# A change to a kernel

A Trainium2 kernel in raw Bass. Each change is traced through the code before it is run; then its result is given, and at the end why.

## The inputs

From the reference program:

~~~python
D_MODEL = 1024
BATCH = 1
SEQ = 512
DEPTH = 1
N_MIXERS = 2
N_ATTN_LAYERS = (DEPTH + N_MIXERS - 1) // N_MIXERS
N_FOURIER_LAYERS = DEPTH // N_MIXERS
N_DIFF_HEADS = 8
DIFF_HEAD_DIM = D_MODEL // N_DIFF_HEADS // 2
DIFF_V_DIM = 2 * DIFF_HEAD_DIM
Q_BLOCK = 128
N_FOURIER_GROUPS = 4
FOURIER_GROUP_DIM = D_MODEL // N_FOURIER_GROUPS
N_EXPERT_GROUPS = 4
EXPERTS_PER_GROUP = 4
N_EXPERTS = N_EXPERT_GROUPS * EXPERTS_PER_GROUP
EXPERT_TOP_K = 2
D_EXPERT = D_MODEL // 2
N_ADA = 6
ADA_INIT_SCALE = 0.5
EPS = 1e-6
DEPTH_2 = 2
N_ATTN_HEADS = 8
HEAD_DIM = D_MODEL // 16
ATTN_DIM = N_ATTN_HEADS * HEAD_DIM
FORGET_BIAS_MEAN = 3.0
POOL_WINDOWS = (2, 4, 8, 16)
N_POOL_GROUPS = len(POOL_WINDOWS)
POOL_GROUP_DIM = D_MODEL // 8
POOL_DIM = N_POOL_GROUPS * POOL_GROUP_DIM
EVEN_IN_DIM = 3 * ATTN_DIM + N_ATTN_HEADS + POOL_DIM
EVEN_MIX_DIM = ATTN_DIM + POOL_DIM
CONV_DIM = D_MODEL
CONV_WIDTH = 31
D_FF = 2816
FFN_CONV_WIDTH = 3
N_EVEN = (DEPTH_2 + 1) // 2
def setup_inputs(seed=0):
    out = dict(first_inputs(seed))
    for name, value in second_inputs(seed + 1).items():
        if name != "x":
            out[name + "_2"] = value
    return out
def setup_inputs(seed=0):
    import zlib
    import numpy as np
    out = dict(_drawn_inputs(seed))
    spreads = {}
    factors = {'norm_mix': 5.969,
     'norm_ffn': 4.306,
     'attn_lam_q1': 200.0,
     'attn_lam_k1': 53.16,
     'attn_lam_q2': 8.0,
     'attn_lam_k2': 8.0,
     'attn_subln': 6.316,
     'router_group_b': 8.0,
     'router_expert_b': 8.0,
     'even_q_norm_g_2': 6.118,
     'even_k_norm_g_2': 4.964,
     'odd_dw_b_2': 3.254,
     'odd_ln_b_2': 6.627,
     'ffn_conv_b_2': 3.172}
    for name, (base, spread) in spreads.items():
        noise = np.random.default_rng([zlib.crc32(name.encode()), seed]).standard_normal(out[name].shape)
        drawn = base * np.exp(spread * noise) if base else spread * noise
        out[name] = __import__('jax').numpy.asarray(drawn.astype(out[name].dtype))
    for name, factor in factors.items():
        out[name] = (out[name] * factor).astype(out[name].dtype)
    return out
~~~

## The kernel

This version passes the check below. Parts that the changes do not touch are left out, as marked.

~~~python
from contextlib import ExitStack
import concourse.bass as bass
from concourse import mybir
F32 = mybir.dt.float32
F32R = mybir.dt.float32r
I32 = mybir.dt.int32
U32 = mybir.dt.uint32
ALU = mybir.AluOpType
ACT = mybir.ActivationFunctionType
AX = mybir.AxisListType
P = 128
T = 512
NT = T // P
D = 1024
KC = D // P
H = 8
DH = 64
NE = 16
# ... lines 19 to 28 left out
PARTS_M = 6
# ... lines 30 to 41 left out
LAST_FIRST = [KC - 1, KC - 2] + list(range(KC - 2))
# ... lines 43 to 74 left out
CONST = Cols([("eps", 1), ("eps2", 1), ("one", 1), ("pick", NT * P), ("ident", P), ("upto", P), ("before", P), ("dist", 2 * T - P), ("causal", P),
# ... lines 76 to 82 left out
class Stream:
    def __init__(self, sem, name, src, raw, hi, lo, loaded=None, before=0):
        self.src, self.raw, self.hi, self.lo = src, raw, hi, lo
        self.loaded = [sem(f"{name}_loaded{s}") for s in range(SLOTS)] if loaded is None else loaded
        self.before = before
# ... lines 88 to 90 left out
    def load(self, sp, i, c, src_i=None):
        s = c % SLOTS
        j = i if src_i is None else src_i
# ... lines 94 to 101 left out
    def split_lo(self, dve, i, c):
        s = c % SLOTS
        dve.wait_ge(self.hi_done, i * SLOTS + (c + 1))
        dve.tensor_tensor(self.lo[:, s, :], self.raw[:, s, :], self.hi[:, s, :].bitcast(F32),
                          ALU.subtract).then_inc(self.lo_done, 1)
# ... lines 107 to 125 left out
        loaded, before = self.loaded[c % RING]
# ... lines 127 to 129 left out
    def split_lo(self, dve, base, c):
        dve.wait_ge(self.hi_done, base + (c + 1))
        dve.tensor_tensor(self.lo[c % PARTS_M], self.ring[:, c % RING], self.hi[c % PARTS_M].bitcast(F32),
                          ALU.subtract).then_inc(self.lo_done, 1)
# ... lines 134 to 139 left out
def build(nc, a, out):
    ctx = ExitStack()
    with ctx:
# ... lines 143 to 244 left out
        with ExitStack() as st:
# ... lines 246 to 250 left out
            y_tok = sb("y_tok", [P, 2, NT, D], stack=st)
# ... lines 252 to 295 left out
        ps = ctx.enter_context(nc.psum_tensor("ps", [P, 8, T], F32))
# ... lines 297 to 320 left out
        def C(name, i=0, w=None):
            s = CONST[name]
            return const[:, s] if w is None else const[:, s.start + i:s.start + i + w]
        def PR(name, i=0, w=None):
            s = PARAM[name]
            return param[:, s] if w is None else param[:, s.start + i:s.start + i + w]
# ... lines 327 to 338 left out
        sm = ExpertStream(sem, a["w_m"], ring, [w_hi[:, s] for s in range(SLOTS)] + [m_hi[:, s] for s in range(PARTS_M - SLOTS)],
                          [w_lo[:, s] for s in range(SLOTS)] + [m_lo[:, s] for s in range(PARTS_M - SLOTS)],
                          [(loaded, 16 * A_GROUPS) for loaded in sa.loaded] + [(in_x, 16), (in_const, 16),
                           (in_x1, 16), (in_param, 48)] + [(landed, 16) for landed in in_ada[SLOTS:]])
        ones_done, cond_done = sems("ones_done cond_done")
        ada_step, mod_done, rb_copied = sems("ada_step mod_done rb_copied")
        late_done = sem("late_done")
        x_new, sq_done, sq_free = sems("x_new sq_done sq_free")
        std_done, rstd_done, rms_step, rb_done = sems("std_done rstd_done rms_step rb_done")
        t_done, hhi_done, hlo_done = sems("t_done hhi_done hlo_done")
        acc_free, v_mm, v_out = sems("acc_free v_mm v_out")
        lam_step, lam_mm, lam_e = sems("lam_step lam_mm lam_e")
        hd_ready, s_ready, s_free, nm_ready, exp_ready = sems("hd_ready s_ready s_free nm_ready exp_ready")
        r_ready, c_ready, a_ready = sems("r_ready c_ready a_ready")
        tr_ready, pt_ready, o_ready, o_copied, o_squared = sems("tr_ready pt_ready o_ready o_copied o_squared")
        o_std_done, o_r_done, o_scaled, o_tr = sems("o_std_done o_r_done o_scaled o_tr")
        h_turned, h_tok_done, shift_done, h_stored, router_mm = sems("h_turned h_tok_done shift_done h_stored router_mm")
        wr_step, bias_mm, gain_diag_done, shift_in, std_split = sems("wr_step bias_mm gain_diag_done shift_in std_split")
        route, route_sel, route_exp, rounds_done = sems("route route_sel route_exp rounds_done")
        onehot_done, slots_done, slot_idx, iota_done, idx_ready = sems("onehot_done slots_done slot_idx iota_done idx_ready")
        first_turned, first_hi, first_lo = lam_mm, bias_mm, wr_step
        rows_known, std_hi_done, row_parts = route, shift_in, gain_diag_done
        ROW_STEPS = 5
        e_turned, e_hi_done, e_lo_done = sems("e_turned e_hi_done e_lo_done")
        silu_done, hid_done, hid_turned, hid_hi_done, hid_lo_done = sems(
# ... lines 364 to 370 stand in the diff
        wf_hi_done, f_mm, f_copied = lam_e, v_mm, cond_done
        wf_done = sem("wf_done")
        f_step, f_exp = sems("f_step f_exp")
        negc_done, glu_zero = ones_done, rb_copied
        sel_done = sem("sel_done")
        c_stored, c_spread = in_c, y_loaded
        win_step, mix_step, mixed_done, pool_mm = sems("win_step mix_step mixed_done pool_mm")
        g_ck, g_nck, g_s, g_free, g_nm, g_exp, g_r, g_p = sems(
            "g_ck g_nck g_s g_free g_nm g_exp g_r g_p")
        g_tr, g_pt, g_o, g_hi, g_lo = sems("g_tr g_pt g_o g_hi g_lo")
        tap0, tap1, conv_done, silu2, gv_done, ghi_done, glo_done, down_done = sems(
            "tap0 tap1 conv_done silu2 gv_done ghi_done glo_done down_done")
        z_done, r_kept_done = sems("z_done r_kept_done")
        pe_taps = sem("pe_taps")
        taps_in, blocks_done = w2_in, sel_done
        m_spread, d_squared, m_rows, d_new = g_tr, g_pt, g_nm, g_exp
        shifted_in = [sem(f"shifted_in{p}") for p in range(2)]
        sig_done, glu_done, dve_tap, prod_done, part_step, part_done, centred, ln_silu = sems(
            "sig_done glu_done dve_tap prod_done part_step part_done centred ln_silu")
        def shifted_rows(p, g, first, sets):
            n = SHIFTS * (sets - 1) + T
            rows = glu[32 * g:32 * (g + 1), p, first:first + n]
# ... lines 393 to 395 left out
        def _(sp):
# ... lines 397 to 435 left out
            for c in range(8):
                sm.load(sp, 0, 0, c)
            for t in range(NT):
                store_tokens(t)
            for c in range(8, RING):
                sm.load(sp, 0, 0, c)
            sp.wait_ge(rounds_done, 1)
            n_rounds = sp.value_load(rounds[0:1, 0:1], min_val=1, max_val=NT)
            with sp.Fori(1, n_rounds * NE) as n:
                e = n & (NE - 1)
                sp.lower_val(e)
                for c in range(RING):
                    sm.load(sp, n * 12, e, c)
            sp.wait_ge(y_free, n_rounds * NE)
            for t in range(NT):
                for choice in range(2):
                    row = choice * T + t * P
                    sp.dma_start(y_tok[:, choice, t], y_dram[row:row + P]).then_inc(y_loaded[t], 16)
# ... lines 454 to 496 left out
            for n, m in enumerate(LAST_FIRST):
# ... lines 498 to 501 left out
        def _(act):
            norm = [0]
            def rms_square(n, j, k, ready=None, src=x, sem=x_new):
                if j == 0:
                    sqrt_table()
                if ready is not None:
# ... lines 508 to 510 left out
            def squares_of_both(ready):
                for j, k in enumerate(LAST_FIRST):
# ... lines 513 to 523 left out
            def split_and_square(stream, i, c0, blocks, n, ready, done=0, behind=None, gain=None):
                for c in range(KC + 1):
                    if done <= c < blocks:
                        stream.split_hi(act, i, c0 + c + AHEAD)
                    if c:
                        if gain is not None:
                            gained_hi(c - 1, gain, ready)
                        rms_square(n, c - 1, c - 1, ready)
                    if behind is not None and c in behind:
                        behind[c]()
            def rms_std(n):
                act.wait_ge(sq_free, 4 + KC * (n + 1))
                act.activation(std, ps[:, sum_bank(n), 0:P], ACT.Sqrt, bias=C("eps"), scale=1.0 / D).then_inc(std_done, 1)
            def hi_parts(at, bias=None, after={}):
                for k in range(KC):
                    act.wait_ge(t_done, at + k + 1)
                    if bias is None:
# ... lines 541 to 564 left out
            def stage_bias(h):
                if h >= 2:
                    act.wait_ge(s_free, NT * (h - 1))
                act.activation(hd_bias[:, h % 2], C("dist"), ACT.Copy, scale=C("slope", h, 1)).then_inc(hd_ready, 1)
# ... lines 569 to 605 left out
            def root_of_o(h0, h1):
                act.wait_ge(o_squared, NT * h1)
                act.activation(o_std[:, :, h0:h1], o_ssq[:, :, h0:h1], ACT.Sqrt, bias=C("eps"), scale=1.0 / P)\
# ... lines 609 to 650 left out
            def gain_diagonals():
                act.wait_ge(mod_done, KC + 1)
                for k in range(KC):
                    act.activation(gain_diag[k], C("ident"), ACT.Copy, scale=scale2[:, k:k + 1]).then_inc(gain_diag_done, 1)
            def shift_by_chunks():
# ... lines 656 to 658 left out
                act.activation(e_hi[:], by_chunks, ACT.Copy).then_inc(shift_done, 1)
                act.activation(shift_rows[:].rearrange("q (k p) -> q k p", k=KC), by_chunks, ACT.Copy, scale=shift_lo_row)\
                   .then_inc(shift_done, 1)
# ... lines 662 to 666 left out
            act.sem_inc(std_split, NT)
            act.activation(scrap[:, 1:2], ones[:, 0:1], ACT.Exp)
            act.sem_inc(silu_done, 1)
            act.sem_inc(y_evicted, 1)
            act.wait_ge(rstd_done, 2)
            for t in range(NT):
# ... lines 673 to 675 left out
                if t < 2:
                    act.wait_ge(route_sel, t + 1)
                    act.activation((r44[:, 1], r4[:, 9])[t], (r44[:, 0], r4[:, 8])[t], ACT.Exp).then_inc(route_exp, 1)
            act.wait_ge(rounds_done, 1)
            n_rounds = act.value_load(rounds[0:1, 0:1], min_val=1, max_val=NT)
# ... lines 681 to 683 left out
            def gate_silu(base, c, n):
                sm.multiplied(act, base, c)
                act.wait_ge(hid_done, n + 1)
                act.activation(e_silu[:], ps[:, 2], ACT.Silu).then_inc(silu_done, 1)
            def hidden_hi(n, dst=None):
                act.wait_ge(hid_turned, n + 2)
                act.activation((hid_hi[:] if dst is None else dst).rearrange("p f c -> p (f c)"), ps[:, 4], ACT.Copy)\
                   .then_inc(hid_hi_done, 1)
            def evict_y(base, c, n, s, bank=5):
                sm.multiplied(act, base, c)
                act.wait_ge(y_free, n + 1)
                act.activation(e_y[s][:].rearrange("p (b c) -> p b c", b=2), ps[:, bank:bank + 2], ACT.Copy).then_inc(y_evicted, 1)
            def expert_act(r, e, s):
# ... lines 697 to 699 left out
                for c in range(8, 20):
                    if not last or c + AHEAD_M < 24:
                        sm.split_hi(act, base, lap, c + AHEAD_M)
                    if c == 12:
                        hidden_hi(n - 1)
                    if c == 13:
                        gate_silu(base, 11, n)
                    if c == 16 and not last:
                        expert_tokens_hi(n + 1)
                    if c == 18 and last:
                        hidden_hi(n, e_hi[:, 0:FEC])
                evict_y(base, 19, n - 1, 1 - s)
                if last:
                    act.wait_ge(y_evicted, n + 1)
                    act.activation(late_hi[0], e_y[0][:], ACT.Copy).then_inc(late_hi_done, 1)
            with act.Fori(0, n_rounds) as r:
                base, lap = r * (12 * NE), r * NE
                act.wait_ge(late_hi_done, r + NT)
                for c in range(AHEAD_M):
                    sm.split_hi(act, base, lap, c)
                    if c == 1:
                        act.wait_ge(first_turned, r + 2)
                        act.activation(e0_hi[:, 0:KC // 2].rearrange("p k c -> p (k c)"), ps[:, FIRST], ACT.Copy).then_inc(first_hi, 1)
                act.wait_ge(e_turned, r * NE + 3)
                act.activation(e0_hi[:, KC // 2:].rearrange("p k c -> p (k c)"), ps[:, FIRST + 1], ACT.Copy).then_inc(e_hi_done, 1)
                for c in range(8):
# ... lines 726 to 731 stand in the diff
                    expert_act(r, m * 2 + 2, 0)
                expert_act(r, NE - 1, 1)
                evict_y(base, 12 * NE - 1, r * NE + (NE - 1), 1, 0)
            act.wait_ge(y_evicted, n_rounds * NE + 1)
            act.activation(late_hi[1], e_y[1][:], ACT.Copy).then_inc(late_hi_done, 1)
            sqrt_table()
            sb_.split_hi(act, 0, 0)
            squares_of_both(KC)
            act.wait_ge(rms_step, 2)
            act.activation(std, rms_t[:, 0], ACT.Sqrt, bias=C("eps2"), scale=1.0 / D).then_inc(std_done, 1)
            act.activation(rms_t[:, 1], ps[:, SSQ, 0:P], ACT.Sqrt, bias=C("eps"), scale=1.0 / D).then_inc(std_done, 1)
            act.sem_inc(sq_done, KC)
            act.wait_ge(w2_in, 32)
            act.activation(wf_hi[:], w_f[:], ACT.Copy).then_inc(wf_hi_done, 1)
            sb_.split_hi(act, 0, 1)
            hi_parts(2 * KC, after={2: 2, 5: 3})
            for c in range(Q2, Q2 + 3):
                sb_.split_hi(act, 0, c)
            act.wait_ge(f_mm, V_MM + 1)
            act.activation(negc[0:H], ps[0:H, 4], ACT.Copy).then_inc(f_copied, 1)
            sb_.multiplied(act, 0, SLOTS - 1)
            for t in range(NT):
# ... lines 754 to 761 left out
            def ln_qk(i, key):
                act.wait_ge(b_ms, 2 * i + key + 1)
                bank = SSQ if i else 2 + key
                act.activation(sq2[:, key], ps[:, bank], ACT.Ln, bias=C("eps")).then_inc(b_ln, 1)
# ... lines 766 to 875 left out
            rms_squares(5, ready=4 * KC, order=LAST_FIRST)
# ... lines 877 to 920 left out
            act.activation(std, d_var, ACT.Sqrt, bias=C("eps")).then_inc(std_done, 1)
# ... lines 922 to 930 left out
        def _(pe):
            def rms_sum(n, k, src=None):
                pe.wait_ge(sq_done, KC * n + k + 1)
                sum_of(tmp[:, k % 4] if src is None else src[:, k], 0, k == 0, k == KC - 1, bank=sum_bank(n))
            def sum_of(sq, at, first, end, by=None, bank=SSQ, free=True):
                for t in range(NT):
                    last = pe.matmul(ps[32 * t:32 * (t + 1), bank, at:at + P], ones[:, 0:32] if by is None else by, sq[:, t * P:(t + 1) * P],
                                     start=first, stop=end, skip_group_check=True, tile_position=(0, 32 * t))
# ... lines 939 to 947 left out
            def spread(rows, bank, done=rb_done):
                for t in range(NT):
                    last = pe.matmul(ps[:, bank, t * P:(t + 1) * P], C("pick", t * P, P), rows, start=True, stop=True,
                                     skip_group_check=True)
                last.then_inc(done, 1)
            def unread(n, bank=2):
                for _ in range(n):
                    pe.matmul(ps[:, bank], C("ident"), const[:, 0:T], start=True, stop=True, skip_group_check=True)
# ... lines 956 to 966 left out
            def product(dst, w, k, first, last, src_hi=None, src_lo=None):
                hi, lo = w
                a_hi = h_hi[:, k] if src_hi is None else src_hi
                a_lo = h_lo[:, k] if src_lo is None else src_lo
                pe.matmul(dst, hi, a_hi, start=first, stop=False, skip_group_check=True)
                pe.matmul(dst, hi, a_lo, start=False, stop=False, skip_group_check=True)
                return pe.matmul(dst, lo, a_hi, start=False, stop=last, skip_group_check=True)
            def two_products(i, c, banks, at=None, stream=sb_, between=None, src=None):
                stream.ready(pe, i, c + 1)
                for k in range(KC):
                    if between is not None:
                        between(k)
                    if at is not None and at(k) is not None:
                        parts_made(k, at(k))
                    for n in range(2):
                        last = product(ps[:, banks + n], stream.parts(c + n, k), k, k == 0, k == KC - 1,
                                       *(() if src is None else (src[0][:, k], src[1][:, k])))
                        if k == KC - 1:
                            last.then_inc(stream.used, 1)
            def product_t(dst, w, k, t, first, last):
                hi, lo = w
                tok = slice(t * P, (t + 1) * P)
                pe.matmul(dst, h_hi[:, k, tok], hi, start=first, stop=False, skip_group_check=True)
                pe.matmul(dst, h_lo[:, k, tok], hi, start=False, stop=False, skip_group_check=True)
                return pe.matmul(dst, h_hi[:, k, tok], lo, start=False, stop=last, skip_group_check=True)
# ... lines 992 to 1017 left out
            def scores(g):
# ... lines 1019 to 1023 left out
                for half in range(2):
                    d = slice(half * DH, (half + 1) * DH)
                    last = pe.matmul(ps[:, s_bank(g) + half], hd_qk[d, h % 2, 0, q * P:(q + 1) * P], hd_qk[d, h % 2, 1, :],
                                     start=True, stop=True, skip_group_check=True)
                last.then_inc(s_ready, 1)
            def turn(g):
# ... lines 1030 to 1032 left out
                for k in range(NT):
                    last = pe.transpose(ps[:, 4, k * P:(k + 1) * P], at_p[:, g % 2 * 2, k * P:(k + 1) * P],
                                        C("ident"))
                last.then_inc(tr_ready, 1)
            def values(g):
# ... lines 1038 to 1041 left out
                for k in range(NT):
                    last = pe.matmul(ps[:, 5 + g % 2, 0:P], at_pt[:, g % 2, k], v[:, k, h * P:(h + 1) * P],
                                     start=(k == 0), stop=(k == NT - 1), skip_group_check=True)
                last.then_inc(o_ready, 1)
            def turn_o(h):
# ... lines 1047 to 1051 left out
                for t in range(NT):
                    last = pe.transpose(ps[:, o_bank(h), t * P:(t + 1) * P], o[:, t, h * P:(h + 1) * P], C("ident"))
# ... lines 1054 to 1062 left out
            def logits(k):
                for t in range(NT):
                    last = pe.matmul(ps[:, RB, t * (NG + NE):(t + 1) * (NG + NE)], x[:, k, t * P:(t + 1) * P], w_r[:, k],
                                     start=(k == 0 and t == 0), stop=(k == KC - 1), skip_group_check=True)
# ... lines 1067 to 1072 left out
            def turn_scaled(k, t):
                return pe.matmul(ps[:, turned_at(t) + k // 4, k % 4 * P:(k % 4 + 1) * P], x[:, k, t * P:(t + 1) * P],
                                 gain_diag[k], start=(k % 4 == 0), stop=False, skip_group_check=True)
# ... lines 1076 to 1079 left out
            pe.wait_ge(lam_step, 2)
            pe.matmul(ps[:, RB, LAM_AT:LAM_AT + 2], ones[0:DH, :], lam_prod[0:DH, :], start=True, stop=True,
                      skip_group_check=True).then_inc(lam_mm, 1)
# ... lines 1083 to 1114 left out
            for m in range(2, KC):
# ... lines 1116 to 1118 left out
                for k in range(KC):
                    last = product(ps[:, p_bank(m)], sa.parts(m, k), k, k == 0, k == KC - 1)
                    if m == 2 and k == 0:
                        pe.wait_ge(wr_step, 2)
                        pe.matmul(ps[:, 0, 0:NG + NE], ones[:], wr_sum, start=True, stop=True, skip_group_check=True)\
# ... lines 1124 to 1150 left out
            pe.matmul(ps[:, SSQ, R_AT:R_AT + NT], std, C("pick").rearrange("p (t c) -> p t c", t=NT)[:, :, 0], start=True,
                      stop=True, skip_group_check=True).then_inc(rb_done, 1)
# ... lines 1153 to 1155 left out
            def add_shift(t):
                rows = slice(32 * t, 32 * (t + 1))
                for b in range(2):
                    last = pe.matmul(ps[:, turned_at(t) + b], std_parts[rows, 1], e_lo[rows, b * NT:(b + 1) * NT], start=False,
                                     stop=True, skip_group_check=True)
# ... lines 1161 to 1169 left out
            pe.wait_ge(route_sel, 3)
            pe.matmul(ps[:, RB, 0:NT * NE], C("before"), r16[:, 0], start=True, stop=False, skip_group_check=True)
            for d in range(1, NT + 1):
                last = pe.matmul(ps[:, RB, d * NE:(NT + 1) * NE], ones[:], r16[:, 0, 0:NT + 1 - d], start=False,
                                 stop=(d == NT), skip_group_check=True)
# ... lines 1175 to 1179 left out
            def slots_of(made):
                pe.wait_ge(onehot_done, made)
                for b in range(2 * NT):
                    last = pe.matmul(ps[:, SSQ, 0:NE * FIELDS], onehot[:, b // NT, b % NT],
                                     tok_table[:, b].rearrange("p e f -> p (e f)"), start=(b == 0), stop=(b == 2 * NT - 1),
                                     skip_group_check=True)
                last.then_inc(slots_done, 1)
            def turn_tokens(pair, n, s):
                pe.wait_ge(fetched[s], pair * 16 + 16)
                pe.wait_ge(e_lo_done, n + 1)
                for k in range(KC):
                    last = pe.transpose(ps[:, k // 4, k % 4 * P:(k % 4 + 1) * P], e_x[s][:, k * P:(k + 1) * P], C("ident"))
                last.then_inc(e_turned, 1)
            def gather_first(r):
                n = r * NE
                pe.wait_ge(onehot_done, r * 3 + 1)
                pe.wait_ge(y_evicted, n + 1)
                for b in range(2):
                    for t in range(NT):
                        if b == 0:
                            pe.wait_ge(h_tok_done, max(t + 1, 3))
                        for j in range(KC // 2):
                            k = b * (KC // 2) + j
                            last = pe.matmul(ps[:, FIRST + b, j * P:(j + 1) * P], h_tok[:, t, k * P:(k + 1) * P], first_of[:, t].bitcast(F32),
                                             start=(t == 0 and j == 0), stop=(t == NT - 1), skip_group_check=True)
                    last.then_inc(e_turned if b else first_turned, 1)
                    if b == 0:
                        slots_of(r * 3 + 3)
# ... lines 1208 to 1214 stand in the diff
                    sm.ready(pe, base, c0 + b)
                    for j in range(2):
                        hi, lo = sm.parts(c0 + b, j, FE)
                        k = 2 * b + j
                        pe.matmul(ps[:, bank], x_hi[:, k], hi, start=(k == 0), stop=False, skip_group_check=True)
                        pe.matmul(ps[:, bank], x_lo[:, k], hi, start=False, stop=False, skip_group_check=True)
                        last = pe.matmul(ps[:, bank], x_hi[:, k], lo, start=False, stop=(k == KC - 1), skip_group_check=True)
                    last.then_inc(sm.used, 1)
            def turn_hidden(n):
                pe.wait_ge(hid_done, n + 2)
                pe.wait_ge(hid_lo_done, n + 1)
                for f in range(FEC):
                    last = pe.transpose(ps[:, 4, f * P:(f + 1) * P], e_hid[:, f * P:(f + 1) * P], C("ident"))
                last.then_inc(hid_turned, 1)
            def expert_down(base, c0, n, bank=5, src=None, turned_in=None):
                s_hi, s_lo = src or (hid_hi, hid_lo)
                pe.wait_ge(hid_lo_done, n + 2)
                if src is None:
                    pe.wait_ge(y_evicted, n + 1)
                for f in range(FEC):
                    if f == turned_in:
                        turn_hidden(n + 1)
                    sm.ready(pe, base, c0 + f)
                    for half in range(2):
                        hi, lo = sm.parts(c0 + f, half, T)
                        dst = ps[:, bank + half]
                        pe.matmul(dst, s_hi[:, f], hi, start=(f == 0), stop=False, skip_group_check=True)
                        pe.matmul(dst, s_lo[:, f], hi, start=False, stop=False, skip_group_check=True)
                        last = pe.matmul(dst, s_hi[:, f], lo, start=False, stop=(f == FEC - 1), skip_group_check=True)
                    last.then_inc(sm.used, 1)
# ... lines 1245 to 1254 left out
                expert_down(base, 16, n - 1, turned_in=2 if isinstance(e, int) else None)
            pe.sem_inc(sm.used, PARTS_M)
            pe.sem_inc(e_turned, 2)
            pe.sem_inc(hid_turned, 1)
            pe.wait_ge(rounds_done, 1)
            n_rounds = pe.value_load(rounds[0:1, 0:1], min_val=1, max_val=NT)
            with pe.Fori(0, n_rounds) as r:
                n = r * NE
                gather_first(r)
                pe.wait_ge(first_lo, r + 5)
                pe.wait_ge(silu_done, n + 1)
                expert_in(r * (12 * NE), 0, 2, n + 2, (e0_hi, e0_lo))
                pe.wait_ge(hid_done, n + 1)
                expert_in(r * (12 * NE), 4, 3, None, (e0_hi, e0_lo), lambda: turn_tokens(r * (NE // 2), n + 1, 1))
                with pe.Fori(0, NE // 2 - 1) as m:
                    pe.wait_ge(e_lo_done, r * NE + m * 2 + 3)
                    expert_pe(r, m * 2 + 1, r * (NE // 2 - 1) + m, 1)
                    pe.wait_ge(e_lo_done, r * NE + m * 2 + 4)
                    expert_pe(r, m * 2 + 2, r * (NE // 2) + m + 1, 0)
                pe.wait_ge(e_lo_done, r * NE + (NE + 1))
                expert_pe(r, NE - 1, 0, 1)
# ... lines 1276 to 1287 stand in the diff
                    for part in (late_hi, late_lo):
                        last = pe.matmul(ps[:, k], part[j][:, k * P:(k + 1) * P], onehot[:, j].rearrange("p t c -> p (t c)"),
                                         start=False, stop=(j == LATE - 1 and part is late_lo), skip_group_check=True)
                last.then_inc(y_turned, 1)
            pe.wait_ge(x_new, KC + 2)
            for j, k in enumerate(LAST_FIRST):
                pe.wait_ge(sq_done, 2 * KC + j + 1)
                sum_of(tmp[:, j % 4], 0, j == 0, j == KC - 1)
                sum_of(tmp[:, j % 4], P, False, j == KC - 1, gain_sq[:, k])
            unread(2)
            pe.wait_ge(rstd_done, 3)
            spread(rstd, RB)
            unread(2)
            pe.wait_ge(wf_done, 1)
            for c in range(SLOTS):
                sb_.ready(pe, 0, c)
                for k in (2 * c, 2 * c + 1):
                    parts_made(k, 2 * KC)
                    for t in range(NT):
                        last = product_t(ps[:, t], sb_.parts(c, k % 2, T), k, t, k == 0, k == KC - 1)
                    gates = product(ps[0:H, 4], (wf_hi[:, k], wf_lo[:, k]), k, k == 0, k == KC - 1)
                last.then_inc(sb_.used, 1)
# ... lines 1310 to 1342 left out
            def mean_square(i, key):
# ... lines 1344 to 1351 left out
                pe.matmul(ps[:, bank], C("pair"), sq2[:, key], start=True, stop=True, skip_group_check=True).then_inc(b_ms, 1)
            def turn_logits():
                pe.wait_ge(f_copied, 1 + 1)
                for t in range(NT):
                    last = pe.transpose(ps[:, RB, t * H:(t + 1) * H], negc[0:H, t * P:(t + 1) * P],
                                        const[0:H, CONST["ident"].start:CONST["ident"].start + H])
                last.then_inc(f_mm, 1)
            def running_sum():
                pe.wait_ge(f_step, 4)
                first = True
                for t in range(NT):
                    for j in range(t + 1):
                        last = pe.matmul(ps[:, RB, (NT + t) * H:(NT + t + 1) * H], C("upto") if j == t else ones[:],
                                         fl[:, 4, j * H:(j + 1) * H], start=first, stop=(j == t), skip_group_check=True)
                        first = False
                last.then_inc(f_mm, 1)
            def turn_sum():
                pe.wait_ge(f_step, 5)
                for t in range(NT):
                    last = pe.transpose(ps[0:H, RB, t * P:(t + 1) * P], cq[:, t], C("ident"))
                last.then_inc(f_mm, 1)
            def first_neg_c():
                pe.wait_ge(negc_done, 1 + 1)
                pe.wait_ge(sel_done, 1)
                pe.matmul(ps[:, 0], sel[0:H, 0], negc[0:H], start=True, stop=True, skip_group_check=True).then_inc(g_ck, 1)
            def pooled(g):
# ... lines 1378 to 1382 left out
                pe.matmul(ps[:, SSQ], w_pool[:, g], win[:, g, 16:], start=True, stop=True, skip_group_check=True)\
                  .then_inc(pool_mm, 1)
            def g_scores(both):
# ... lines 1386 to 1392 left out
                for j in range(2):
                    d = slice(j * DH, (j + 1) * DH)
                    pe.matmul(ps[:, 2 * j, 0:(q + 1) * P], qk2[d, i % 2, 0, q * P:(q + 1) * P], qk2[d, i % 2, 1, 0:(q + 1) * P],
                              start=True, stop=False, skip_group_check=True)
                for j in range(2):
                    pe.matmul(ps[:, 2 * j, q * P:(q + 1) * P], C("ident"), C("causal"), start=False, stop=True,
                              skip_group_check=True).then_inc(g_s, 1)
            def g_turn(g):
# ... lines 1401 to 1403 left out
                for k in range(head_step(g)[2] + 1):
                    last = pe.transpose(ps[:, 4, k * P:(k + 1) * P], tmp[:, g % 4, k * P:(k + 1) * P], C("ident"))
                last.then_inc(g_tr, 1)
            def g_values(both):
# ... lines 1408 to 1411 left out
                for k in range(q + 1):
                    for j in range(2):
                        last = pe.matmul(ps[j * DH:(j + 1) * DH, RB, 0:P], v2[:, k, i * P + j * DH:i * P + (j + 1) * DH], pt2[:, j, k],
                                         start=(k == 0), stop=(k == q), skip_group_check=True, tile_position=(0, j * DH))
# ... lines 1416 to 1492 left out
            def ffn_pe(f, n, h_at, i0, c0):
# ... lines 1494 to 1508 left out
                two_products(i0, c0, 0, lambda k: h_at, between=statistics)
# ... lines 1510 to 1527 left out
                def down(i, c, k, first, last_k):
                    sb_.ready(pe, i, c)
                    for m in LAST_FIRST:
                        last = product(ps[:, m], sb_.parts(c, m), None, first, last_k, gv_hi[:, k], gv_lo[:, k])
                        if last_k and m != LAST_FIRST[-1]:
# ... lines 1533 to 1545 left out
            def taps(it, p, last=False):
# ... lines 1547 to 1552 left out
                for n in range(sets):
                    for g in range(GROUPS):
                        done = pe.matmul(ps[32 * g:32 * (g + 1), 4 + p], blocks[:, at + (g * sets + n)],
                                         shifted[:, p, g, SHIFTS * n:SHIFTS * n + T], start=(n == 0), stop=(n == sets - 1),
                                         skip_group_check=True, tile_position=(0, 32 * g))
# ... lines 1558 to 1597 left out
        def _(dve):
# ... lines 1599 to 1601 left out
            def normalise(h_at, gain, bias=None, after={}):
# ... lines 1603 to 1605 left out
                def lo(k):
                    dve.wait_ge(hhi_done, h_at + k + 1)
                    if bias is None:
# ... lines 1609 to 1624 left out
            for n in range(2):
                dve.tensor_tensor(lam_prod[0:DH, n:n + 1], PR("lam", 2 * n, 1)[0:DH], PR("lam", 2 * n + 1, 1)[0:DH],
                                  ALU.mult).then_inc(lam_step, 1)
            dve.tensor_scalar(subln[:], PR("subln"), 1.0 - LAM_INIT, None, ALU.mult).then_inc(lam_step, 1)
# ... lines 1629 to 1661 left out
            dve.tensor_tensor(neg_lam[:, 0:1], lam_exp[:, 1:2], lam_exp[:, 0:1], ALU.subtract).then_inc(lam_step, 1)
            dve.wait_ge(lam_step, 4)
            dve.tensor_scalar(neg_lam[:, 1:2], neg_lam[:, 0:1], LAM_INIT, None, ALU.subtract).then_inc(lam_step, 1)
            dve.wait_ge(lam_step, 5)
# ... lines 1666 to 1759 left out
            link(dve.tensor_reduce(out=row_kind[:, 0:4], in_=C("ident").rearrange("p (t c) -> p c t", t=NT)[:, 0:4], axis=AX.X,
# ... lines 1761 to 1797 left out
            dve.wait_ge(shift_done, 2)
# ... lines 1799 to 1803 left out
            dve.sem_inc(sm.lo_done, RING)
# ... lines 1805 to 1808 left out
            pri = over(C("pri"), 1, T4)
# ... lines 1810 to 1816 left out
            for n in range(3):
                link(dve.tensor_copy(numbers[:, n // 2, n % 2], C("tok")))
            link(dve.tensor_scalar(numbers[:, 1, 1], C("tok"), float(T), None, ALU.add))
            for j in range(LATE):
                link(dve.tensor_scalar(dst_late[:, j:j + 1], C("tok")[:, 0:1], FAR, float(2 * T + j), ALU.mult, ALU.add))
            dve.tensor_scalar(iota_r[:], C("iota"), 1.0, None, ALU.add).then_inc(iota_done, 1)
# ... lines 1823 to 1842 left out
            pri_all = over(C("pri"), 1, [P, NT * NG, 4])
# ... lines 1844 to 1867 left out
            dve.tensor_tensor(r44[:, 0], group_lg, over(group_top, 2, T4), ALU.subtract).then_inc(route_sel, 1)
# ... lines 1869 to 1881 left out
            dve.tensor_reduce(out=r4[:, 8], in_=r44[:, 7], axis=AX.X, op=ALU.add).then_inc(route_sel, 1)
# ... lines 1883 to 1885 left out
            dve.tensor_tensor(r16[:, 0], r16[:, 1], r16[:, 2], ALU.add).then_inc(route_sel, 1)
# ... lines 1887 to 1926 left out
                   .then_inc(e_lo_done, 1)
            def hidden_lo(n, hi=hid_hi[:], lo=hid_lo[:]):
                dve.wait_ge(hid_hi_done, n + 1)
                dve.tensor_tensor(lo.rearrange("p f c -> p (f c)"), ps[:, 4], hi.bitcast(F32).rearrange("p f c -> p (f c)"),
                                  ALU.subtract).then_inc(hid_lo_done, 1)
            def hidden(base, c, n, e):
                dve.wait_ge(silu_done, n + 2)
                dve.wait_ge(hid_turned, n + 1)
                sm.multiplied(dve, base, c)
                gate = slot_gate[:, e:e + 1] if isinstance(e, int) else slot_gate[:, bass.ds(e, 1)]
                dve.scalar_tensor_tensor(out=e_hid[:], in0=ps[:, 3], scalar=gate, in1=e_silu[:], op0=ALU.mult,
                                         op1=ALU.mult).then_inc(hid_done, 1)
            def expert_dve(r, e):
                n = r * NE + e
                base = r * (12 * NE) + (e * 12 - 12)
                last = isinstance(e, int)
                for c in range(8, 20):
                    if not last or c + AHEAD_M < 24:
                        sm.split_lo(dve, base, c + AHEAD_M)
                    if c == 12:
                        hidden_lo(n - 1)
                    if c == 16:
# ... lines 1949 to 1956 stand in the diff
                dve.tensor_scalar(iota_r[:], iota_r[:], float(P), None, ALU.add).then_inc(iota_done, 1)
                dve.wait_ge(iota_done, r + 2)
                first_wanted()
                slots_wanted()
            dve.sem_inc(hid_done, 1)
            dve.sem_inc(hid_lo_done, 1)
            dve.sem_inc(e_lo_done, 1)
            dve.wait_ge(rounds_done, 1)
# ... lines 1965 to 1970 stand in the diff
                dve.wait_ge(slot_idx, r * 3 + 1)
                dve.scalar_tensor_tensor(out=slot_rows_f[:], in0=over(slot_table[:, :, 2], 1, [P, 2, NE]), scalar=-4096.0,
                                         in1=slot_table[:, :, 0:2].rearrange("p e f -> p f e"), op0=ALU.mult, op1=ALU.add)\
                   .then_inc(slot_idx, 1)
# ... lines 1975 to 1981 stand in the diff
                sm.split_lo(dve, base, 1)
                sm.split_lo(dve, base, 2)
                dve.wait_ge(e_hi_done, r * NE + 1)
                dve.tensor_tensor(e0_lo[:, KC // 2:].rearrange("p k c -> p (k c)"), ps[:, FIRST + 1],
                                  e0_hi[:, KC // 2:].bitcast(F32).rearrange("p k c -> p (k c)"), ALU.subtract).then_inc(e_lo_done, 1)
# ... lines 1987 to 1995 stand in the diff
            dve.wait_ge(sm.lo_done, n_rounds * (12 * NE) + RING)
            dve.sem_inc(sb_.lo_done, SLOTS)
# ... lines 1998 to 2004 stand in the diff
            dve.wait_ge(slots_done, n_rounds)
            for j in range(LATE):
                dve.tensor_tensor(onehot[:, j], over(token_at[:, j], 2, [P, NT, P]), over(C("iota"), 1, [P, NT, P]),
                                  ALU.is_equal).then_inc(late_lo_done, 1)
            for j in range(LATE):
                dve.wait_ge(late_hi_done, n_rounds + (NT + j))
                dve.tensor_tensor(late_lo[j], e_y[j][:], late_hi[j].bitcast(F32), ALU.subtract).then_inc(late_lo_done, 1)
            gain = over(PR("norm_final"), 2, [P, KC, 32])
            dve.tensor_tensor(gain_sq, gain, gain, ALU.mult)
            for n, k in enumerate(LAST_FIRST):
                dve.wait_ge(y_turned, n + 1)
                dve.scalar_tensor_tensor(out=x[:, k], in0=ps[:, k], scalar=mod[:, 5 * KC + k:5 * KC + k + 1],
                                         in1=x[:, k], op0=ALU.mult, op1=ALU.add).then_inc(x_new, 1)
            sb_.split_lo(dve, 0, 0)
            dve.tensor_tensor(gain_e[:], PR("norm_final"), PR("even_norm"), ALU.mult)
            dve.wait_ge(sq_free, 4 + KC * 4)
            dve.tensor_scalar(rms_t[:, 3], ps[:, SSQ, 0:P], C("eps"), None, ALU.mult).then_inc(rms_step, 1)
            dve.wait_ge(rms_step, 1)
            dve.tensor_tensor(rms_t[:, 0], ps[:, SSQ, P:2 * P], rms_t[:, 3], ALU.add).then_inc(rms_step, 1)
            dve.wait_ge(std_done, 3)
            dve.reciprocal(rstd, std).then_inc(rstd_done, 1)
            dve.wait_ge(std_done, 4)
# ... lines 2027 to 2039 left out
            dve.tensor_copy(sel[0:H, 0], const[0:H, CONST["ident"].start:CONST["ident"].start + 1].broadcast_to([H, P]))\
# ... lines 2041 to 2067 left out
            def mix(g):
                w = win[:, g]
                dve.wait_ge(win_step, (g + 1) * (g + 2) // 2)
                dve.tensor_tensor(fix16[:, g % 2], w[:, 16:32], C("invcount", 16 * g, 16), ALU.mult).then_inc(mix_step, 1)
# ... lines 2072 to 2156 left out
            def ffn_dve(f, n, h_at, i0, c0):
# ... lines 2158 to 2198 left out
                for n, m in enumerate(LAST_FIRST):
# ... lines 2200 to 2331 left out
        def _(pool):
            def settle(slot):
                return pool.tensor_tensor(pool_carrier[:, slot:slot + 1], C("one"), C("one"), ALU.mult)
# ... lines 2335 to 2346 left out
            pool.wait_ge(shift_done, 2)
            pool.memset(e_x[1][:], 0.0).then_inc(zeroed, 1)
            pool.wait_ge(rounds_done, 1)
            n_rounds = pool.value_load(rounds[0:1, 0:1], min_val=1, max_val=NT)
# ... lines 2351 to 2365 left out
            def scatter(r, e, s, copied):
                pool.tensor_copy(dst_e[:, s:s + 1], column(slot_dst, e)).then_inc(idx_ready, 1)
                pool.wait_ge(idx_ready, copied)
                pool.wait_ge(y_evicted, r * NE + e + 2)
# ... lines 2370 to 2372 left out
            def scatter_late(r):
                pool.wait_ge(idx_ready, r * COPIES + 1)
                pool.wait_ge(y_evicted, r * NE + 1)
# ... lines 2376 to 2381 left out
            def scattered_to(r, e):
                pool.wait_ge(scattered, r * (16 * NE) + e * 16 + (16 * LATE + 16))
                settle(2).then_inc(y_free, 1)
            with pool.Fori(0, n_rounds) as r:
                pool.wait_ge(slot_idx, r * 3 + 3)
                done = r * COPIES
                gather(r, 1, 1, done + 2)
                gather(r, 2, 0, done + 3)
                scatter_late(r)
                gather(r, 3, 1, done + 4)
                gather(r, 4, 0, done + 5)
                scatter(r, 0, 0, done + 6)
                with pool.Fori(0, NE // 2 - 3) as m:
                    gather(r, m * 2 + 5, 1, done + m * 4 + 7)
                    scattered_to(r, m * 2)
                    scatter(r, m * 2 + 1, 1, done + m * 4 + 8)
                    gather(r, m * 2 + 6, 0, done + m * 4 + 9)
                    scattered_to(r, m * 2 + 1)
                    scatter(r, m * 2 + 2, 0, done + m * 4 + 10)
                gather(r, NE - 1, 1, done + (2 * NE - 5))
                for e in range(NE - 5, NE - LATE):
                    scattered_to(r, e - 1)
# ... lines 2404 to 2409 stand in the diff
            pool.memset(u2[:, :, 0:16], 0.0).then_inc(zeroed, 1)
            pool.wait_ge(zeroed, Y_ZEROED + 4)
            def window(g, d):
                n, w = g * (g + 1) // 2 + d, 2 ** d
                src = u2[:, g] if d == 0 else win[:, g] if (g - d) % 2 else win_tmp[:]
                dst = win_tmp[:] if (g - d) % 2 else win[:, g]
                if d == 0:
                    pool.wait_ge(zeroed, Y_ZEROED + 4)
                    pool.wait_ge(u2_done, g + 1)
                else:
                    pool.wait_ge(win_step, n)
                pool.tensor_tensor(dst[:, 2 * w - 1:], src[:, 2 * w - 1:], src[:, w - 1:16 + T - w], ALU.add)\
                   .then_inc(win_step, 1)
            for g in range(NG):
                for d in range(g + 1):
                    window(g, d)
            add_squares(4)
            pool.wait_ge(x_new, 5 * KC)
            settle(0)
            pool.sem_inc(part_done, 2)
            pool.sem_inc(part_step, 4)
            pool.wait_ge(taps_in, 32 + 16)
# ... lines 2432 to 2468 left out
def constants():
# ... lines 2470 to 2473 left out
    f[:, CONST["ident"]] = p == c
# ... lines 2475 to 2567 left out
~~~

## The check

Each version is built for the chip and then run in the instruction-level simulator with its race detector on. The run must end, and the outputs must be finite and agree with the reference within bounds. A version can fail by a data race, a semaphore race, a deadlock, NaN or inf, wrong values, a read of memory that it has not written, or a refusal by the build. The simulator fills memory that was never written with NaN and refuses most reads of bytes that still belong to an earlier tile.

## Change 1, to the kernel above

~~~diff
--- before.py
+++ after.py
@@ -364,7 +364,7 @@
             "silu_done hid_done hid_turned hid_hi_done hid_lo_done")
         y_evicted, scattered, y_free, y_added, y_turned = sems("y_evicted scattered y_free y_added y_turned")
         y_loaded = in_ada
-        late_step, late_hi_done, late_lo_done = lam_step, std_split, route_sel
+        late_step, late_hi_done, late_lo_done, y_last_added = lam_step, std_split, route_sel, shift_done
         out_sem = sem("out_sem")
         w2_in, b_sq, b_ms, b_ln, b_rt, qk_new = sems("w2_in b_sq b_ms b_ln b_rt qk_new")
         v2_done, zeroed, u2_done = sems("v2_done zeroed u2_done")
@@ -726,6 +726,7 @@
                     sm.split_hi(act, base, lap, c + AHEAD_M)
                     if c == 5:
                         gate_silu(base, 3, r * NE)
+                    if c == 6:
                         expert_tokens_hi(r * NE + 1)
                 with act.Fori(0, NE // 2 - 1) as m:
                     expert_act(r, m * 2 + 1, 1)
@@ -1208,7 +1209,7 @@
             def expert_in(base, c0, bank, second_half=None, src=None, between=None):
                 x_hi, x_lo = src or (e_hi, e_lo)
                 for b in range(4):
-                    if b == 1 and between is not None:
+                    if b == 2 and between is not None:
                         between()
                     if b == 2 and second_half is not None:
                         pe.wait_ge(e_lo_done, second_half)
@@ -1276,12 +1277,21 @@
                 expert_down(r * (12 * NE), 12 * NE - 4, r * NE + (NE - 1), 0, (e_hi, e_lo))
             pe.wait_ge(sm.used, n_rounds * (12 * NE) + PARTS_M)
             pe.sem_inc(sb_.used, SLOTS)
+            def turn_y(t, k):
+                pe.matmul(ps[:, k, t * P:(t + 1) * P], y_tok[:, 0, t, k * P:(k + 1) * P], C("ident"), start=(t == 0),
+                          stop=False, is_transpose=True, skip_group_check=True)
+            pe.wait_ge(y_evicted, n_rounds * NE)
+            for t in range(NT):
+                if t == NT - 1:
+                    pe.wait_ge(y_last_added, 2 + 1)
+                else:
+                    pe.wait_ge(y_added, t + 1)
+                for k in LAST_FIRST[:KC - 2]:
+                    turn_y(t, k)
             pe.wait_ge(y_evicted, n_rounds * NE + 1)
-            pe.wait_ge(y_added, NT)
-            for k in LAST_FIRST:
+            for k in LAST_FIRST[KC - 2:]:
                 for t in range(NT):
-                    pe.matmul(ps[:, k, t * P:(t + 1) * P], y_tok[:, 0, t, k * P:(k + 1) * P], C("ident"), start=(t == 0),
-                              stop=False, is_transpose=True, skip_group_check=True)
+                    turn_y(t, k)
             pe.wait_ge(late_lo_done, 3 + 2 * LATE)
             for k in LAST_FIRST:
                 for j in range(LATE):
@@ -1949,8 +1959,6 @@
                         hidden(base, 15, n, e)
                         if not last:
                             expert_tokens_lo(n + 1)
-                    if last and c == 10:
-                        next_round(r)
                     if last and c == 17:
                         hidden_lo(n, e_hi[:, 0:FEC], e_lo[:, 0:FEC])
             def next_round(r):
@@ -1965,6 +1973,7 @@
             n_rounds = dve.value_load(rounds[0:1, 0:1], min_val=1, max_val=NT)
             with dve.Fori(0, n_rounds) as r:
                 base = r * (12 * NE)
+                sm.split_lo(dve, base, 0)
                 dve.wait_ge(slots_done, r + 1)
                 dve.wait_ge(idx_ready, r * COPIES + 1)
                 dve.tensor_copy(slot_table[:].rearrange("p e f -> p (e f)"), ps[:, SSQ, 0:NE * FIELDS]).then_inc(slot_idx, 1)
@@ -1975,7 +1984,6 @@
                 dve.wait_ge(slot_idx, r * 3 + 2)
                 dve.tensor_scalar(slot_rows[:], slot_rows_f[:], 4096.0, None, ALU.add).then_inc(slot_idx, 1)
                 dve.tensor_tensor(slot_gate[:], slot_table[:, :, 3], slot_table[:, :, 4], ALU.add)
-                sm.split_lo(dve, base, 0)
                 dve.wait_ge(first_hi, r + 2)
                 dve.tensor_tensor(e0_lo[:, 0:KC // 2].rearrange("p k c -> p (k c)"), ps[:, FIRST],
                                   e0_hi[:, 0:KC // 2].bitcast(F32).rearrange("p k c -> p (k c)"), ALU.subtract).then_inc(first_lo, 1)
@@ -1987,9 +1995,10 @@
                 sm.split_lo(dve, base, 3)
                 for c in range(4, 8 + AHEAD_M):
                     sm.split_lo(dve, base, c)
-                    if c == 9:
+                    if c == 10:
                         expert_tokens_lo(r * NE + 1)
                 hidden(base, 7, r * NE, 0)
+                next_round(r)
                 with dve.Fori(1, NE - 1) as e:
                     expert_dve(r, e)
                 expert_dve(r, NE - 1)
@@ -1998,7 +2007,7 @@
             for t in range(NT):
                 dve.tensor_scalar(token_at[:, :, t], slot_rows_f[:, 0, NE - LATE:NE], 4096.0 - t * P, None, ALU.add)\
                     .then_inc(late_step, 1)
-            for t in range(NT):
+            for t in range(NT - 1):
                 dve.wait_ge(y_loaded[t], 16 + 32)
                 dve.tensor_tensor(y_tok[:, 0, t], y_tok[:, 0, t], y_tok[:, 1, t], ALU.add).then_inc(y_added, 1)
             dve.wait_ge(late_step, 5 + NT)
@@ -2404,6 +2413,8 @@
                     scatter(r, e, e % 2, done + (2 * NE - 4 + e - (NE - 5)))
                 pool.tensor_copy(dst_late[:], slot_dst[:, NE - LATE:NE]).then_inc(idx_ready, 1)
                 scattered_to(r, NE - LATE - 1)
+            pool.wait_ge(y_loaded[NT - 1], 16 + 32)
+            pool.tensor_tensor(y_tok[:, 0, NT - 1], y_tok[:, 0, NT - 1], y_tok[:, 1, NT - 1], ALU.add).then_inc(y_last_added, 1)
             pool.wait_ge(scattered, n_rounds * (16 * NE))
             pool.wait_ge(y_turned, KC)
             settle(0)
~~~

### Trace

1. Hunks in order, effects only.
 - Names: `y_last_added` becomes another name for `shift_done`.
 - ACT: `expert_tokens_hi(r * NE + 1)` goes from c == 5 to c == 6 (reads the turned tokens, writes `e_hi`).
 - PE `expert_in`: `between()`, here `turn_tokens` into banks 0 and 1, goes from b == 1 to b == 2.
 - PE tail: `turn_y` over `LAST_FIRST[:KC - 2]` runs after `y_evicted >= n_rounds * NE`; the remaining two k run after `n_rounds * NE + 1`. Waits on `y_added` become one per t, and t = 3 uses `y_last_added`.
 - DVE: `next_round(r)` moves from the last expert to just after `hidden(base, 7, ...)`; `split_lo` of chunk 0 moves to the loop's head; `expert_tokens_lo` goes from c == 9 to c == 10; the add for t = 3 is removed.
 - Pool: the add for t = 3 is placed after the rounds, incrementing `y_last_added`.

2. Semaphore alias: can `shift_done` be met by the wrong increment? The printed increments are two ACT copies in `shift_by_chunks`, each adding 1; DVE and Pool wait for 2. Pool adds the third only after its own `pool.wait_ge(shift_done, 2)`, so the earlier waits cannot be met by it. PE's wait for `2 + 1` needs all three. This closes on the printed increments.

3. Shifted token turn: does a cycle arise? The guard `c + AHEAD_M < 24` with c at most 19 has an effect only for `AHEAD_M` of at least 5, and there are 6 part slots. With 5, ACT at c = 6 splits chunk 11 into the slot of chunk 5. PE multiplies chunks 4 and 5 (b = 0, 1) and then turns the tokens. With 6, ACT at c = 6 splits chunk 12, in the slot of chunk 6, which PE multiplies after the turn. The turn waits only for `fetched[1]` and `e_lo_done >= r * NE + 2`, the latter from DVE's second `e0_lo` half, which is before c = 4. PE is therefore never held by `expert_tokens_hi` here. DVE's range(4, 8 + AHEAD_M) reaches at least 11, so c == 10 does occur. No cycle follows.

4. `split_lo` of chunk 0 at the loop's head: it waits for `hi_done >= base + 1`. ACT splits chunk 0 before its c == 1 wait for `first_turned`. ACT's leading wait is `late_hi_done >= r + NT`: NT comes from `act.sem_inc(std_split, NT)` and one per earlier round from the last expert's ACT code. No DVE action of round r is needed for it. The chunk order of `lo_done` stays 0, 1, 2, so its counts are unchanged.

5. `next_round` earlier: can PE still read `onehot` or `first_of` of round r? `slots_of` increments `slots_done` on its last matmul, and DVE waits `slots_done >= r + 1` near the loop's head. `first_of` is read for b = 0 and b = 1; the last b = 1 matmul increments `e_turned`, ACT waits `r * NE + 3` and then increments `e_hi_done`, and DVE waits `r * NE + 1` before the second half of `e0_lo`. Both reads precede the rewrite. The iota wait, r + 2, is met by its own increment. `next_round` is defined ahead of the call. The bodies of `first_wanted` and `slots_wanted` are left out, so nothing further can be read from them.

6. Pool's add: the operands are `y_tok[:, 0, 3]` and `y_tok[:, 1, 3]`, SBUF tensors, legal for Pool, which the Trainium skill bars only from PSUM. It waits `y_loaded[3] >= 16 + 32`, the DMA's full count after both choice loads. DVE no longer writes t = 3 and its other adds touch t = 0..2, so the halves are disjoint. PE waits on the increment of that add itself.

7. Transposes with t outermost: each bank gets start=True at t = 0 and start=False for t = 1..3, on disjoint columns. The Trainium skill's PSUM page says that first_mm clears the bits of the whole bank, and a later write lands by overwrite where the bit is clear. Interleaving different banks does not clear one another's bits, so the values hold if the banks are free.

8. Are the banks free? `LAST_FIRST = [KC - 1, KC - 2] + list(range(KC - 2))` is [7, 6, 0, 1, 2, 3, 4, 5]. The early slice `[:KC - 2]` is 7, 6, 0, 1, 2, 3; the late slice is 4, 5.
 Count of `y_evicted`: one from `act.sem_inc(y_evicted, 1)` and one per eviction. With n_rounds = 1, experts 0..14 bring it to 16 and expert 15 to 17. PE's early wait is for 16, so expert 15's eviction is not covered.
 Its bank: `evict_y(base, 12 * NE - 1, r * NE + (NE - 1), 1, 0)` against `evict_y(base, c, n, s, bank=5)` gives s = 1, bank = 0. It reads `ps[:, 0:2]`, banks 0 and 1. The matching down projection is `expert_down(..., r * NE + (NE - 1), 0, (e_hi, e_lo))`, also banks 0 and 1.
 So PE's `turn_y(0, 0)` and `turn_y(0, 1)` write banks that this eviction reads, before the wait for 17. The two banks held back, 4 and 5, include neither.

9. Does `y_added` order it indirectly? `y_added` at t = 0 follows DVE's wait for `y_loaded[0]`, whose loads follow `sp.wait_ge(y_free, n_rounds * NE)`. The last eviction waits `y_free >= n + 1` with n = n_rounds * NE - 1, the same value. So that value is reached without the last eviction, and SP and ACT are released side by side. DVE before its adds waits `lo_done` and then writes `token_at`; its last expert's waits concern hidden work ahead of ACT's eviction. ACT's next increment after the eviction is `late_hi_done`, which DVE awaits only after the adds. PE's `sm.used` wait concerns its own matmuls. No path carries expert 15's eviction to the early transposes.

10. The other early banks: 6 belongs to expert 14's eviction, banks 5 and 6, which count 16 covers. Bank 2 was read by SiLU and bank 3 by `hidden`, both before expert 15's turned hidden values exist. Bank 7's last uses are not settled by the printed lines, since `SSQ` and `RB` are defined elsewhere. No second fault is claimed there.

11. Weighing: the semaphore alias, token shift, `next_round` and Pool add hold. The deciding fault is the unordered PE write of banks 0 and 1 against ACT's final read of the same banks. The PSUM page states that two engines on one bank and quadrant need a semaphore guard. The loads make a late write probable in time, but a race detector asks for an order, and none exists. The forecast is a data race on PSUM.

Verdict before the run: it fails with a data race (chance of passing: 6 in 100).

### Result

The version failed with a data race.

~~~text
PsumBankConflict: PSUM bank conflict (core 0): PE WRITE(ps) and the earlier Activation READ(ps) both use PSUM bank 0, partitions 0-31, and nothing orders them: the earlier instruction is Activation instruction #511 and engine PE is only synchronized with Activation instructions through #509.
Prior Instruction I-1607 : ACT Activation wait:S[y_free]>=R[Activation_tmp_1546] out=[dt.float32@e_y1_set:[[1024, 128], [1, 1024]]] in=[dt.float32@ps_set:[[4096, 128], [1, 1024]], 0, 1, 0] func=ActivationFunctionType.Copy  update:S[y_evicted]++1
Current Instruction I-5204 :  PE Matmult out=[dt.float32@ps_set:[[4096, 128], [1, 128]]] in=[dt.float32@const_set+515:[[2259, 128], [1, 128]], dt.float32@y_tok_set:[[8192, 128], [1, 128]]] start_tensor_calc=True stop_tensor_calc=False is_transpose=True tile_size=(128, 128) tile_position=(0, 0) 
~~~

## Trying a fix

Step 8 found this fault. The Activation READ, instruction #511, which waits on y_free and fills e_y1, is expert 15's evict_y; Matmult I-5204 is turn_y(0, 0). The count of 16 covers Activation only through #509, so k = 0 and 1 must be the held-back pair.

~~~diff
--- before.py
+++ after.py
@@ -1287,8 +1287,8 @@
                 else:
                     pe.wait_ge(y_added, t + 1)
-                for k in LAST_FIRST[:KC - 2]:
+                for k in LAST_FIRST[:2] + LAST_FIRST[4:]:
                     turn_y(t, k)
             pe.wait_ge(y_evicted, n_rounds * NE + 1)
-            for k in LAST_FIRST[KC - 2:]:
+            for k in LAST_FIRST[2:4]:
                 for t in range(NT):
                     turn_y(t, k)
~~~

Banks 0 and 1 now wait for n_rounds * NE + 1. Banks 4 and 5 become early: ACT's hidden_hi on bank 4 and expert 14's eviction of banks 5 and 6 precede the increment to n_rounds * NE, and expert_down has waited for DVE's hidden_lo. Each k is still turned once, before the late products. Bank 7 and left-out users of shift_done or y_tok remain the small risk, since the first message may hide a later fault. Chance of passing: 88 in 100.

The patched version passed the check.

The run confirms that the message is gone and that no second fault showed behind it in the check; the patched version was not run on a chip. The patch cures the fault: turns into banks 0 and 1 wait for expert 15's eviction. It gives up nothing of the change, since six values of k still go early and two wait.

## Why change 1 failed

The rule that decides the case is the Trainium skill's: two engines that use one PSUM bank and quadrant need a semaphore between them, whichever of them reads or writes. Before the change, `pe.wait_ge(y_evicted, n_rounds * NE + 1)` stood before every transpose and supplied it. By that skill, an overlap on a chip raises `PSUM_COLLISION` with wrong data, and an earlier PE write would replace expert 15's result; not run.

The trace in hindsight. The forecast was right. Step 8 decided it, and step 9 closed the indirect path through `y_added`; the message confirms that nothing orders the pair. Step 3 rested on a guess that `AHEAD_M` is 5 or 6, since its value is left out. Step 5 left `first_wanted` and `slots_wanted` unread, and step 10 left bank 7 open. The patched version keeps all of these and passes, which settles those doubts for the check alone, not for a chip.

To carry over. When PSUM accesses are moved ahead of a semaphore wait, list by bank number which reads and writes of other engines the weaker count leaves uncovered. For each, check that another path orders the pair or that the reordered index list really holds that bank back.
